# Transformer pass with GLA, MLA, FFN, pooling and sparse attention

A Trainium2 kernel in raw Bass, and a series of changes to it. Each change is traced through the code, then its result is given.

The kernel runs a chain of matrix products, norms, rotations and attention passes, with one instruction stream per engine ordered by semaphores. Weight pieces land by DMA in four `w_raw` slots; for split products ScalarE makes the high part and VectorE the low part (`cut`), each in two slots, and TensorE waits on `cut_lo` before it multiplies. TensorE raises `piece_done` once per piece and fills two alternating PSUM tiles, and `taken` is raised once a tile has been evacuated. Loops over turns repeat a body of two tiles, with wait counts advanced by `per(i, n)`. Attention is a pipeline of units through `bank[0]` to `bank[3]`, with a semaphore for each stage.

## The inputs

The reference program's inputs, by name, type and shape:

~~~text
x: float32 [1, 256, 2048]
c: float32 [1, 2048]
positions: int32 [1, 256]
ada_w: float32 [1, 2048, 12288]
ada_b: float32 [1, 12288]
norm_mix_g: float32 [1, 2048]
w_in: float32 [1, 2048, 11344]
gla_gk_w: float32 [1, 16, 1024]
gla_gk_b: float32 [1, 1024]
gla_onorm_g: float32 [1, 512]
gla_wo: float32 [1, 2048, 2048]
mla_q_norm_g: float32 [1, 512]
mla_wuq: float32 [1, 512, 3072]
mla_kv_norm_g: float32 [1, 512]
mla_wukv: float32 [1, 512, 4096]
mla_wo: float32 [1, 2048, 2048]
w_out: float32 [1, 2048, 2048]
norm_ffn_g: float32 [1, 2048]
ffn_w_in: float32 [1, 2048, 11264]
ffn_w_down: float32 [1, 5632, 2048]
final_norm_g: float32 [2048]
mem_2: float32 [1, 256, 2048]
positions_2: int32 [1, 256]
norm_g_2: float32 [2, 2048]
mem_norm_g_2: float32 [2, 2048]
w_mem_kv_2: float32 [2, 2048, 1024]
w_out_2: float32 [2, 2048, 2048]
a_w_in_2: float32 [1, 2048, 4096]
a_w_pool_2: float32 [1, 4, 384, 384]
a_pool_scale_2: float32 [1, 1536]
b_w_in_2: float32 [1, 2048, 4132]
kv_norm_g_2: float32 [2048]
w_kv_2: float32 [2048, 3072]
cmp_pe_2: float32 [2, 32, 128]
cmp_w1_2: float32 [2, 4096, 256]
cmp_w2_2: float32 [2, 256, 128]
final_g_2: float32 [2048]
~~~

## The kernel

This version passes the check below. Parts that the changes do not touch are left out, as marked.

~~~python
import math
from contextlib import ExitStack
import numpy as np
import concourse.bass as bass
from concourse import mybir
F32 = mybir.dt.float32
F32R = mybir.dt.float32r
I32 = mybir.dt.int32
ALU = mybir.AluOpType
ACT = mybir.ActivationFunctionType
AX = mybir.AxisListType
P = 128
S = 256
TT = S // P
D = 2048
DC = D // P
NT = 512
BLK = NT // P
EPS = 1e-6
GLA_H, GLA_DK, GLA_DV, RANK = 4, 256, 512, 16
LEVELS = 7
MLA_H, NOPE, ROPE, QR, KVR = 16, 128, 64, 512, 512
HALF_H = MLA_H // 2
FFN = 5632
FFN_PARTS = (6, 5)
MEM_H, HD = 4, 128
POOL_W, POOL_G, POOL_GC = 1536, 4, 384
NSA_H, NSA_G = 12, 4
CMP_LEN, CMP_STRIDE, CMP_HID = 32, 16, 256
NCMP = (S - CMP_LEN) // CMP_STRIDE + 1
NEG = -1e30
W_Q, W_K, W_V, W_G = 0, 1024, 2048, 4096
W_GK = 6144
W_CQ = W_GK + RANK
W_CKV = W_CQ + QR
W_KR = W_CKV + KVR
W_GA = W_KR + ROPE
W_GB = W_GA + D
B_Q, B_GL = 0, NSA_H * HD
B_ZQ = B_GL + 3 * NSA_H
B_QM = B_ZQ + NSA_H * HD
B_ZM = B_QM + MEM_H * HD
CONST = {}
# ... lines 44 to 49 left out
CONST_W = _at
GLA_SLOTS = LEVELS + 1
GLA_CONST_W = 3 * GLA_SLOTS * P
VECTORS = {}
# ... lines 54 to 60 left out
VEC_W = _at
def constants():
    t = np.arange(P)
    c = np.zeros((P, CONST_W), np.float32)
    def put(name, a):
        at, w = CONST[name]
        c[:, at:at + w] = a
# ... lines 68 to 70 left out
    for m in range(P):
        rot[(m + 32, m) if m % 64 < 32 else (m - 32, m)] = -1.0 if m % 64 < 32 else 1.0
    put("rot_mla", rot)
    rot = np.zeros((P, P))
    for m in range(32):
        rot[(m + 16, m) if m < 16 else (m - 16, m)] = -1.0 if m < 16 else 1.0
    put("rot_nsa", rot)
    put("causal", np.concatenate([np.zeros((P, P)), np.where(t[None, :] <= t[:, None], 0.0, NEG)], 1))
# ... lines 79 to 98 left out
class Product:
    def __init__(self, name, tiles, kp, kc=4, width=NT, split=True, mode="T", dmas=1):
        self.name, self.tiles, self.kp, self.kc, self.width = name, tiles, kp, kc, width
        self.split, self.mode, self.dmas = split, mode, dmas
        for b in (2, 4):
            if (b * kp) % 4 == 0 and tiles % b == 0:
                break
        self.body, self.turns = (b, tiles // b) if tiles % b == 0 and (b * kp) % 4 == 0 else (tiles, 1)
PRODUCTS = [Product("mem_k0", 1, 4), Product("mem_v0", 1, 4, mode="N"),
            Product("mem_k1", 1, 4), Product("mem_v1", 1, 4, mode="N"),
            Product("ada", 24, 4, split=False),
            Product("gla_q", 2, 4), Product("gla_k", 2, 4), Product("gla_v", 4, 4, mode="N"),
            Product("gla_gk", 1, 1, kc=16, width=RANK, split=False),
            Product("gla_g", 4, 4), Product("gate_a", 4, 4), Product("gla_wo", 4, 4),
            Product("mla_cq", 1, 4), Product("mla_ckv", 1, 4),
            Product("mla_kr", 1, 1, kc=16, width=P, split=False, dmas=2),
            Product("gate_b", 4, 4)]
for _h in range(2):
    PRODUCTS += [Product(f"mla_qn{_h}", 2, 1, dmas=4), Product(f"mla_qr{_h}", 1, 1, dmas=4),
                 Product(f"mla_k{_h}", 2, 1, dmas=4), Product(f"mla_v{_h}", 2, 1, mode="N", dmas=4)]
PRODUCTS += [Product("mla_wo", 4, 4), Product("w_out", 4, 4)]
for _h, _n in enumerate(FFN_PARTS):
    PRODUCTS += [Product(f"ffn_in{_h}", 2 * _n, 4), Product(f"ffn_down{_h}", 4, _n)]
PRODUCTS += [Product("pool_u", 3, 4), Product("pool_zu", 3, 4), Product("pool_qm", 1, 4), Product("pool_zm", 1, 4),
             Product("pool_w", 4, 1, kc=3, width=POOL_GC), Product("pool_out", 4, 4),
             Product("nsa_kc", 1, 4), Product("nsa_vc", 1, 4),
             Product("nsa_ks", 1, 4), Product("nsa_vs", 1, 4, mode="N"),
             Product("nsa_kw", 1, 4), Product("nsa_vw", 1, 4, mode="N"),
             Product("cmp_k1", 1, 4, kc=8, width=CMP_HID, split=False),
             Product("cmp_k2", 1, 1, kc=2, width=HD, split=False),
             Product("cmp_v1", 1, 4, kc=8, width=CMP_HID, split=False),
             Product("cmp_v2", 1, 1, kc=2, width=HD, split=False, mode="C"),
             Product("nsa_q", 3, 4), Product("nsa_gl", 1, 1, kc=16, width=3 * NSA_H, split=False, mode="N"),
             Product("nsa_zq", 3, 4), Product("nsa_qm", 1, 4), Product("nsa_zm", 1, 4),
             Product("nsa_out", 4, 4)]
G = {}
LANDED = []
_in_slot = [0] * 4
_p = _s = _t = 0
for _i, _g in enumerate(PRODUCTS):
    _g.p0, _g.s0, _g.t0 = _p, _s, _t
    for _ in range(_g.tiles * _g.kp):
        _in_slot[len(LANDED) % 4] += 16 * _g.dmas
        LANDED.append(_in_slot[len(LANDED) % 4])
    _p += _g.tiles * _g.kp
    _s += _g.tiles * _g.kp * _g.split
    _t += _g.tiles
    _g.p1, _g.t1 = _p, _t
    _next = PRODUCTS[_i + 1] if _i + 1 < len(PRODUCTS) else None
    _g.ahead = bool(_g.split and _next and _next.split and (_g.turns == 1 or _next.dmas == 1))
    _g.first_ahead = _i > 0 and PRODUCTS[_i - 1].ahead
    G[_g.name] = _g
class Norm:
    def __init__(self, name, n, split=True):
        self.name, self.n, self.split = name, n, split
NORMS = [Norm("mem0", DC), Norm("mem1", DC), Norm("mix", DC)]
NORMS += [Norm(f"gla{h}", GLA_DV // P, split=False) for h in range(GLA_H)]
NORMS += [Norm("cq", QR // P), Norm("ckv", KVR // P), Norm("ffn", DC), Norm("final1", DC, split=False),
          Norm("pool", DC), Norm("kv", DC), Norm("nsa", DC), Norm("final2", DC, split=False)]
N = {}
_a = _c = 0
for _i, _g in enumerate(NORMS):
    _g.k, _g.a0, _g.c0 = _i, _a, _c
    _a += _g.n // 2
    _c += _g.n * _g.split
    N[_g.name] = _g
ROPES = [("mla_kr", 1), ("mla_q0", BLK), ("mla_q1", BLK), ("nsa_ks", BLK), ("nsa_kw", BLK), ("cmp_k", 1), ("nsa_q", NSA_H)]
ROPE0 = {}
_a = 0
for _n, _w in ROPES:
    ROPE0[_n] = _a
    _a += _w
PLAIN_BEFORE = {}
_a = 0
for _g in NORMS:
    PLAIN_BEFORE[_g.name] = _a
    _a += 0 if _g.split else _g.n
STEPS = {"gla_g": 2, "mla_wo": 3, "w_out": 1, "ffn_in0": 2, "ffn_down0": 1, "ffn_in1": 2, "ffn_down1": 1, "pool_w": 3}
STEP0 = {}
_a = 0
for _g in PRODUCTS:
    if _g.name in STEPS:
        STEP0[_g.name] = _a
        _a += STEPS[_g.name] * (_g.tiles // 2 if _g.name.startswith("ffn_in") else _g.tiles)
N_VEC_DMA = sum((a + w - 1) // P - a // P + 1 for a, w in VECTORS.values())
TURNS_BEFORE_OUT = 4
class Steps:
    def __init__(self, eng, sem):
        self.eng, self.sem, self.n = eng, sem, 0
    def wait(self, ins):
        self.n += 1
        ins.then_inc(self.sem, 1)
        self.eng.wait_ge(self.sem, self.n)
def program(nc, A, out):
    with ExitStack() as ctx:
        def sem(name):
            return ctx.enter_context(nc.semaphore(name))
        base = (nc.sbuf_base + 63) // 64 * 64
        arena = ctx.enter_context(nc.sbuf_tensor("arena", [P, (nc.sbuf_usable_end - base - 64) // 4], F32))
        KB = 1024
        RAW, WHI, WLO, XB, HB, OB, BIG, SMALL = (k * KB for k in (0, 32, 48, 64, 80, 112, 144, 192))
        def at(name, off, shape, dt=F32):
            return nc.alloc_sbuf_tensor_at(name, shape, dt, offset=base + off)
# ... lines 202 to 274 left out
        def keep(name, shape, dt=F32):
            off = small[0]
            small[0] += (4 * int(np.prod(shape[1:])) + 31) // 32 * 32
            assert base + small[0] <= nc.sbuf_usable_end, small[0]
            return at(name, off, shape, dt)
# ... lines 280 to 294 left out
        tile_ps = [ctx.enter_context(nc.psum_tensor(f"tile_ps{i}", [P, 1024], F32)) for i in range(2)]
        misc_ps = [ctx.enter_context(nc.psum_tensor(f"misc_ps{i}", [P, 1024], F32)) for i in range(2)]
        bank = [misc_ps[i // 2][:, (i % 2) * 512:(i % 2 + 1) * 512] for i in range(4)]
        def cst(name):
            a, w = CONST[name]
            return const[:, a:a + w]
        def vec(name, i=0, n=1):
            a, _ = VECTORS[name]
            return cols[:, a + i:a + i + n]
# ... lines 304 to 307 left out
        H_OUT = (h_hi, h_lo)
        SCRATCH, SOURCE, DEST, GAIN = {}, {}, {}, {}
        SHIFT = {"mix": mod[:, 0:DC], "ffn": mod[:, 3 * DC:4 * DC]}
# ... lines 311 to 325 left out
        mem_store = [nc.dram_tensor(f"mem_store{i}", (P, 2, 1024), F32, kind="Internal").ap() for i in range(2)]
# ... lines 327 to 342 left out
        tab_arg, tab_ready = sem("tab_arg"), sem("tab_ready")
        rp_rot, rp_done = sem("rp_rot"), sem("rp_done")
        z_ready, z_abs, la_ready = sem("z_ready"), sem("z_abs"), sem("la_ready")
        gl_e, gl_ex, gl_qk, gl_att = sem("gl_e"), sem("gl_ex"), sem("gl_qk"), sem("gl_att")
        gl_red, gl_o, gl_out = sem("gl_red"), sem("gl_o"), sem("gl_out")
        at_s, at_masked, at_max, at_exp = sem("at_s"), sem("at_masked"), sem("at_max"), sem("at_exp")
        at_p, at_t, at_pt, at_o, at_fin = (sem(f"at_{n}") for n in ("p", "t", "pt", "o", "fin"))
        pl_t, pl_hi, pl_lo = sem("pl_t"), sem("pl_hi"), sem("pl_lo")
        zp_ready = sem("zp_ready")
        def rows(w, chunks=None):
            return w.rearrange("(c p) n -> p c n", p=P)
# ... lines 354 to 362 left out
        def plain(w, col):
            return lambda i, tb, g, q: (w[:, g.kc * q:g.kc * (q + 1), bass.ds(i * (g.body * NT) + col + tb * NT, NT)]
                                        if g.turns > 1 else w[:, g.kc * q:g.kc * (q + 1), col + tb * NT:col + tb * NT + NT])
        def ffn_cols(part):
            first = sum(FFN_PARTS[:part]) * NT
            return lambda i, tb, g, q: ffn_in[:, 4 * q:4 * q + 4,
                                              bass.ds(i * (g.body // 2 * NT) + first + tb // 2 * NT + tb % 2 * FFN, NT)]
        def ffn_rows(part):
            c0 = sum(FFN_PARTS[:part]) * BLK
            def src(i, tb, g, q):
                cs = slice(c0 + 4 * q, c0 + 4 * q + 4)
                if g.turns > 1:
                    return ffn_down[:, cs, bass.ds(i * (g.body * NT) + tb * NT, NT)]
                return ffn_down[:, cs, tb * NT:tb * NT + NT]
            return src
        SRC = {"mem_k0": plain(mem_kv[0], 0), "mem_v0": plain(mem_kv[0], NT),
# ... lines 379 to 397 left out
        for hf in range(2):
# ... lines 399 to 404 left out
            SRC[f"ffn_down{hf}"] = ffn_rows(hf)
        def turns(eng, g, peel_last=False):
            if g.turns == 1:
                yield 0, True
                return
            n = g.turns - 1 if peel_last else g.turns
            with eng.Fori(0, n) as i:
                yield i, not peel_last
            if peel_last:
                yield g.turns - 1, True
        def per(i, n):
            return 0 if isinstance(i, int) and i == 0 else i * n
        def all_taken(eng, g):
            for b in range(2):
# ... lines 419 to 421 left out
        def tile_is_done(eng, g, i, tb):
            eng.wait_ge(piece_done, g.p0 + (tb + 1) * g.kp + per(i, g.body * g.kp))
        def last_taken(eng, g, i, tb):
            t = g.t0 + tb - 1
            eng.wait_ge(taken[t % 2], t // 2 + 1 + per(i, g.body // 2))
        def psum_tile(g, tb):
            return tile_ps[(g.t0 + tb) % 2], taken[(g.t0 + tb) % 2]
# ... lines 429 to 465 left out
        UNITS = {"mla0": mla_units(0), "mla1": mla_units(1), "mem_a": mem_units(), "nsa": nsa_units(),
# ... lines 467 to 469 left out
        for name, us in UNITS.items():
            U0[name], FIN0[name] = n_u, n_f
            n_u += len(us)
            n_f += sum(u["last"] for u in us)
            UNITS[name] = us
        block = ctx.enter_context(nc.Block())
        @block.sync
        def _(sp):
# ... lines 478 to 480 left out
            for name, (at0, w) in VECTORS.items():
                v = A[name]
                v = v.rearrange(" ".join(f"a{k}" for k in range(len(v.shape))) + " -> (" +
                                " ".join(f"a{k}" for k in range(len(v.shape))) + ")") if len(v.shape) > 1 else v
                v = v.rearrange("(r p) -> r p", p=P)
# ... lines 486 to 557 left out
        def _(pool):
            for i, name in enumerate(("positions", "positions_2")):
                if i:
                    pool.wait_ge(at_t, U0["mem_a"] + len(UNITS["mem_a"]))
                pool.dma_start(probs[:, 2, :].bitcast(I32), A[name].broadcast_to([P, S])).then_inc(ld_pos, 16)
        @block.tensor
        def _(pe):
            def mm(o, l, r, start, stop):
                return nc.tensor.matmul(o, l, r, start=start, stop=stop, skip_group_check=True)
            def product(name, x_hi, x_lo=None, ready=()):
                g = G[name]
                for s_, v_ in ready:
                    pe.wait_ge(s_, v_)
                for i, _ in turns(pe, g):
                    for tb in range(g.body):
                        ps, tk = psum_tile(g, tb)
                        use = (g.t0 + tb) // 2
                        if use:
                            pe.wait_ge(tk, use + per(i, g.body // 2))
                        for q in range(g.kp):
                            p = g.p0 + tb * g.kp + q
                            if g.split:
                                s_ = g.s0 + tb * g.kp + q
                                pe.wait_ge(cut_lo, s_ + 1 + per(i, g.body * g.kp))
                                slots = [w_hi[s_ % 2], w_lo[s_ % 2]]
                                passes = [(0, x_hi), (1, x_hi), (0, x_lo)]
                            else:
                                pe.wait_ge(landed[p % 4], LANDED[p] + per(i, 16 * g.body * g.kp // 4))
                                slots, passes = [w_raw[p % 4]], [(0, x_hi)] + ([(0, x_lo)] if x_lo else [])
                            w = [t[:, 0:g.kc * g.width].rearrange("p (c n) -> p c n", c=g.kc) for t in slots]
                            for c in range(g.kc):
                                k = q * g.kc + c
                                begin, end = k == 0, k == g.kp * g.kc - 1
                                for a, (wi, xx) in enumerate(passes):
                                    first, final = begin and a == 0, end and a == len(passes) - 1
                                    xk = xx(tb, k)
                                    if g.mode == "T":
                                        n = xk.shape[-1]
                                        pad = 1 if n == 1 else S
                                        for b in range((g.width + P - 1) // P):
                                            m = min(P, g.width - b * P)
                                            last = mm(ps[0:m, b * pad:b * pad + n], w[wi][:, c, b * P:b * P + m], xk,
                                                      first and (b * pad) % 512 == 0, final)
                                    elif g.mode == "N":
                                        for tt in range(TT):
                                            last = mm(ps[:, tt * 512:tt * 512 + g.width],
                                                      xk[:, tt * P:(tt + 1) * P], w[wi][:, c, :], first, final)
                                    else:
                                        for gg in range(NSA_G):
                                            last = mm(ps[0:NCMP, gg * HD:(gg + 1) * HD],
                                                      xk[:, gg * NCMP:(gg + 1) * NCMP], w[wi][:, c, :],
                                                      first and gg == 0, final)
                            last.then_inc(piece_done, 1)
            def of(t, c0=0):
                return lambda tb, k: t[:, c0 + k, :]
# ... lines 613 to 622 left out
            def rotate(name, rot, chunks):
                for j, t in enumerate(chunks):
                    k = ROPE0[name] + j
                    if k >= 2:
                        pe.wait_ge(rp_done, k - 1)
                    mm(bank[1 + k % 2][:, 0:t.shape[-1]], rot, t, True, True).then_inc(rp_rot, 1)
            def attention(name):
                us, u0, f0 = UNITS[name], U0[name], FIN0[name]
                n, fins = len(us), f0
                for s_ in range(n + 3):
                    if s_ < n:
                        u = us[s_]
                        if u0 + s_ >= 2:
                            pe.wait_ge(at_masked, u0 + s_ - 1)
                        for e, (l, r) in enumerate(u["scores"]):
                            last = mm(bank[s_ % 2][:, 0:u["nk"]], l, r, e == 0, e == len(u["scores"]) - 1)
                        last.then_inc(at_s, 1)
                    if 0 <= s_ - 2 < n:
                        e, u = s_ - 2, us[s_ - 2]
                        pe.wait_ge(at_p, u0 + e + 1)
                        if u0 + e:
                            pe.wait_ge(at_pt, u0 + e)
                        for j in range(len(u["v"])):
                            k = min(P, u["nk"] - j * P)
                            last = nc.tensor.transpose(bank[2][0:k, j * P:(j + 1) * P],
                                                       probs[:, (u0 + e) % 3, j * P:j * P + k], ident)
                        last.then_inc(at_t, 1)
                    if 0 <= s_ - 3 < n:
                        e, u = s_ - 3, us[s_ - 3]
                        pe.wait_ge(at_pt, u0 + e + 1)
                        if u["first"] and fins:
                            pe.wait_ge(at_fin, fins)
                        for j, v in enumerate(u["v"]):
                            k = min(P, u["nk"] - j * P)
                            last = mm(bank[3][:, 0:P], v, probs_t[0:k, (u0 + e) % 2, j, :],
                                      u["first"] and j == 0, u["last"] and j == len(u["v"]) - 1)
                        fins += u["last"]
                        last.then_inc(at_o, 1)
# ... lines 661 to 666 left out
            for k in range(8):
                if k % 4 == 0:
                    pe.wait_ge(ld_x if k else ld_mem, 16)
                src = x_rows if k >= 4 else mem_rows
                if k >= 2:
# ... lines 672 to 765 left out
            for hf in range(2):
# ... lines 767 to 773 left out
                all_taken(pe, G[f"mla_v{hf}"])
                pe.wait_ge(rp_done, ROPE0[f"mla_q{hf}"] + BLK)
                attention(f"mla{hf}")
            fin = lambda a: [(at_fin, FIN0[a] + sum(u["last"] for u in UNITS[a]))]
# ... lines 778 to 819 left out
            all_taken(pe, G["nsa_zm"])
            pe.wait_ge(rp_done, ROPE0["nsa_q"] + NSA_H)
            attention("nsa")
            pe.wait_ge(ld_mkv, 64)
# ... lines 824 to 836 left out
        def _(act):
# ... lines 838 to 844 left out
            def product(name, take=None):
                g = G[name]
                if g.split and not g.first_ahead:
                    cut(g, 0, g.s0, g.p0)
                for i, last in turns(act, g, peel_last=g.split and not g.ahead):
                    for tb in range(g.body):
                        if g.split:
                            for q in range(1, g.kp + 1):
                                e = tb * g.kp + q
                                if not (e == g.body * g.kp and last and not g.ahead):
                                    cut(g, i, g.s0 + e, g.p0 + e)
                        if take:
                            ps, tk = psum_tile(g, tb)
                            tile_is_done(act, g, i, tb)
                            take(i, tb, g, ps, tk)
            def copy_to(dst, func=ACT.Copy, scale=1.0, pre=()):
                def take(i, tb, g, ps, tk):
# ... lines 862 to 866 left out
                    src = ps[0:d.shape[0], 0:n]
                    if len(d.shape) == 3:
                        src = src.rearrange("p (a b) -> p a b", a=d.shape[1])
                    elif len(d.shape) == 4:
                        src = src.rearrange("p (a b c) -> p a b c", a=d.shape[1], b=d.shape[2])
                    f(d, src, func, scale=scale).then_inc(tk, 1)
                return take
            def chunks(t):
                return lambda i, tb, g: t[:, bass.ds(per(i, g.body * BLK) + tb * BLK, BLK), :]
            def columns(t):
                return lambda i, tb, g: t[:, :, bass.ds(per(i, g.body * NT) + tb * NT, NT)]
            def norm(name):
# ... lines 879 to 881 left out
                for j in range(n.n // 2):
                    if j >= 2 or n.k:
                        act.wait_ge(nm_acc, n.a0 + j - 1 if j >= 2 else n.a0)
                    f(sq[:, j % 2, :].rearrange("p (a b) -> p a b", a=2), src(slice(2 * j, 2 * j + 2)),
                      ACT.Square).then_inc(nm_sq, 1)
                act.wait_ge(nm_var, n.k + 1)
                f(rstd[:], var[:], ACT.Sqrt).then_inc(nm_std, 1)
                if n.split:
                    tmp, hi = SCRATCH[name][1], DEST[name][0]
                    shift = SHIFT.get(name)
                    for c in range(n.n):
                        act.wait_ge(nm_t, n.c0 + c + 1)
                        f(hi[:, c, :], tmp[:, c % 2, :], ACT.Identity,
                          bias=shift[:, c:c + 1] if shift is not None else 0.0).then_inc(nm_hi, 1)
            def attention(name):
                us, u0 = UNITS[name], U0[name]
                n = len(us)
                for s_ in range(n + 2):
                    if s_ < n:
                        k = u0 + s_
                        p = probs[:, k % 3, 0:us[s_]["nk"]]
                        act.wait_ge(at_max, k + 1)
                        f(p, p, ACT.Exp, bias=stats[:, k % 4:k % 4 + 1],
                          accum_out=stats[:, 4 + k % 4:5 + k % 4]).then_inc(at_exp, 1)
                    if 0 <= s_ - 2 < n:
                        k, u = u0 + s_ - 2, us[s_ - 2]
                        act.wait_ge(at_t, k + 1)
                        if k >= 2:
                            act.wait_ge(at_o, k - 1)
                        nv = len(u["v"])
                        r = min(P, u["nk"])
                        f(probs_t[0:r, k % 2, 0:nv, :], bank[2][0:r, 0:nv * P].rearrange("p (a b) -> p a b", a=nv),
                          ACT.Copy).then_inc(at_pt, 1)
            def tables(k):
                act.wait_ge(tab_arg, k + 1)
                f(rope_sin[:], probs[:, 1, :], ACT.Sin).then_inc(tab_ready, 1)
                f(rope_cos[:], probs[:, 0, :], ACT.Sin, scale=-1.0, bias=half_pi).then_inc(tab_ready, 1)
            for k in range(8):
                if k % 2 == 0:
                    act.wait_ge(turned, k + 1)
                    dst = x if k >= 4 else mem_t
                    f(dst[:, k % 4 * 4:k % 4 * 4 + 4, :], tile_ps[0][:].rearrange("p (a b) -> p a b", a=4),
                      ACT.Copy).then_inc(turn_out[0], 1)
# ... lines 925 to 949 left out
            for k in range(2 * GLA_H):
                for e in (2 * k, 2 * k + 1):
# ... lines 952 to 956 left out
                    f(decay[e % 2][:], misc_ps[e % 2][:].rearrange("p (a b) -> p a b", a=GLA_SLOTS),
                      ACT.Exp).then_inc(gl_ex, 1)
                if k % 2 == 0 and k:
                    hd = k // 2 - 1
                    act.wait_ge(gl_o, hd + 1)
# ... lines 962 to 967 left out
            def silu_g(i, tb, g, ps, tk):
                if tb == 0:
                    act.wait_ge(nm_plain, PLAIN_BEFORE["gla3"] + 4)
                f(gla_tmp[:, tb % 2, :], ps[:], ACT.Silu).then_inc(silu_ready, 1)
# ... lines 972 to 982 left out
            for hf in range(2):
                free = [(piece_done, G["gate_b"].p1)] if hf == 0 else [(at_o, U0["mla0"] + 2 * HALF_H)]
                product(f"mla_qn{hf}", copy_to(lambda i, tb, g: mla_q[:, 4 * tb:4 * tb + 4, :], pre=free))
                product(f"mla_qr{hf}", copy_to(lambda i, tb, g: mla_qr[:, :, :]))
# ... lines 987 to 1019 left out
            norm("kv")
            product("nsa_kc", copy_to(lambda i, tb, g: kc[:, :, :], pre=[(at_fin, FIN0["nsa"])]))
            product("nsa_vc", copy_to(lambda i, tb, g: vc[:, :, :]))
            product("nsa_ks", copy_to(lambda i, tb, g: ks[:, :, :]))
# ... lines 1024 to 1027 left out
            for n_, kv in enumerate("kv"):
                def hid(i, tb, g, ps, tk):
                    f(hidden[:], ps[:, 0:512].rearrange("p (a b) -> p a b", a=2)[:, :, 0:n60],
                      ACT.Silu).then_inc(tk, 1)
                product(f"cmp_{kv}1", hid)
                product(f"cmp_{kv}2", copy_to(lambda i, tb, g: k_cmp[:, :] if kv == "k" else v_cmp[:, :]))
            norm("nsa")
            product("nsa_q", copy_to(chunks(nsa_q)))
            def gate_take(i, tb, g, ps, tk):
                f(gates[:], ps[:].rearrange("p (a b) -> p a b", a=2)[:, :, 0:3 * NSA_H], ACT.Sigmoid).then_inc(tk, 1)
# ... lines 1038 to 1050 left out
        def _(dve):
            v = nc.vector
            own = Steps(dve, dve_step)
            def f32(t):
                return t.bitcast(F32)
            def cut(g, i, s_, p):
                dve.wait_ge(cut_hi, s_ + 1 + per(i, g.body * g.kp))
                v.tensor_tensor(w_lo[s_ % 2][:], w_raw[p % 4][:], f32(w_hi[s_ % 2][:]),
                                ALU.subtract).then_inc(cut_lo, 1)
            def product(name, take=None):
                g = G[name]
                if g.split and not g.first_ahead:
                    cut(g, 0, g.s0, g.p0)
                for i, last in turns(dve, g, peel_last=g.split and not g.ahead):
                    for tb in range(g.body):
                        if g.split:
                            for q in range(1, g.kp + 1):
                                e = tb * g.kp + q
                                if not (e == g.body * g.kp and last and not g.ahead):
                                    cut(g, i, g.s0 + e, g.p0 + e)
                        if take:
                            ps, tk = psum_tile(g, tb)
                            take(i, tb, g, ps, tk)
            def step(i, tb, g, j, ins):
                ins.then_inc(tile_step, 1)
                k = STEPS[g.name]
                dve.wait_ge(tile_step, STEP0[g.name] + k * tb + j + 1 + per(i, k * g.body))
            def in_chunks(t, n=BLK):
                return t.rearrange("p (a b) -> p a b", a=n)
            def some(t, i, tb, g, n=BLK):
                return t[:, bass.ds(per(i, g.body * n) + tb * n, n), :]
            def split_to(i, tb, g, j, src, hi, lo, tk):
                step(i, tb, g, j, v.tensor_copy(hi, src))
                v.tensor_tensor(lo, src, f32(hi), ALU.subtract).then_inc(tk, 1)
            def norm(name):
# ... lines 1086 to 1092 left out
                own.wait(v.reciprocal(rstd[:], rstd[:]))
                if not n.split:
                    for c in range(n.n):
                        v.scalar_tensor_tensor(DEST[name][0][:, c, :], src(c), gain[:, c:c + 1], rstd[:],
# ... lines 1097 to 1100 left out
                for c in range(n.n + 1):
# ... lines 1102 to 1106 left out
                    if c:
                        e = c - 1
                        dve.wait_ge(nm_hi, n.c0 + e + 1)
                        if shift is None:
                            ins = v.tensor_tensor(lo[:, e, :], tmp[:, e % 2, :], f32(hi[:, e, :]), ALU.subtract)
                        else:
                            ins = v.scalar_tensor_tensor(lo[:, e, :], tmp[:, e % 2, :], shift[:, e:e + 1],
                                                         f32(hi[:, e, :]), ALU.add, ALU.subtract)
                        ins.then_inc(nm_lo, 1)
            def rotate(name, chunks, cos=None, sin=None):
                for j, t in enumerate(chunks):
                    k = ROPE0[name] + j
                    n = t.shape[-1] if len(t.shape) == 2 else t.shape[1] * t.shape[2]
                    dve.wait_ge(rp_rot, k + 1)
                    if k:
                        dve.wait_ge(rp_done, k)
                    src = bank[1 + k % 2][:, 0:n]
                    tmp = var[:, 0:n]
                    if len(t.shape) == 3:
                        src, tmp = (a.rearrange("p (a b) -> p a b", a=t.shape[1]) for a in (src, tmp))
                    v.tensor_tensor(tmp, src, sin if sin is not None else rope_sin[:], ALU.mult)
                    own.wait(v.tensor_tensor(t, t, cos if cos is not None else rope_cos[:], ALU.mult))
                    v.tensor_tensor(t, t, tmp, ALU.add).then_inc(rp_done, 1)
                dve.wait_ge(rp_done, k + 1)
            def attention(name):
                us, u0, fins = UNITS[name], U0[name], FIN0[name]
                n = len(us)
                for s_ in range(n + 4):
                    if s_ < n:
                        u, k = us[s_], u0 + s_
                        p = probs[:, k % 3, 0:u["nk"]]
                        dve.wait_ge(at_s, k + 1)
                        if k >= 3:
                            dve.wait_ge(at_t, k - 2)
                        if u["add"] is None:
                            v.tensor_scalar(p, bank[s_ % 2][:, 0:u["nk"]], u["scale"], None, ALU.mult).then_inc(at_masked, 1)
                        else:
                            v.scalar_tensor_tensor(p, bank[s_ % 2][:, 0:u["nk"]], u["scale"], u["add"],
                                                   ALU.mult, ALU.add).then_inc(at_masked, 1)
                        dve.wait_ge(at_masked, k + 1)
                        v.tensor_reduce(stats[:, k % 4:k % 4 + 1], p, AX.X, ALU.max, negate=True).then_inc(at_max, 1)
                    if 0 <= s_ - 1 < n:
                        u, k = us[s_ - 1], u0 + s_ - 1
                        p = probs[:, k % 3, 0:u["nk"]]
                        r = stats[:, 8 + k % 2:9 + k % 2]
                        dve.wait_ge(at_exp, k + 1)
                        own.wait(v.reciprocal(r, stats[:, 4 + k % 4:5 + k % 4]))
                        if u["mul"] is not None:
                            rg = stats[:, 10 + k % 2:11 + k % 2]
                            own.wait(v.tensor_tensor(rg, r, u["gate"], ALU.mult))
                            v.scalar_tensor_tensor(p, p, rg, u["mul"], ALU.mult, ALU.mult).then_inc(at_p, 1)
                        elif u["gate"] is not None:
                            v.tensor_scalar(p, p, r, u["gate"], ALU.mult, ALU.mult).then_inc(at_p, 1)
                        else:
                            v.tensor_scalar(p, p, r, None, ALU.mult).then_inc(at_p, 1)
                    if 0 <= s_ - 4 < n and us[s_ - 4]["last"]:
                        u, k = us[s_ - 4], u0 + s_ - 4
                        dve.wait_ge(at_o, k + 1)
                        hi, lo = o_hi[:, u["chunk"], u["q"]], o_lo[:, u["chunk"], u["q"]]
                        src = bank[3][:, 0:P]
                        if fins:
                            dve.wait_ge(at_fin, fins)
                        fins += 1
                        if u["z"] is not None:
                            own.wait(v.tensor_tensor(var[:, 0:P], src, u["z"], ALU.mult))
                            src = var[:, 0:P]
                        own.wait(v.tensor_copy(hi, src))
                        v.tensor_tensor(lo, src, f32(hi), ALU.subtract).then_inc(at_fin, 1)
            def tables(k):
                dve.wait_ge(ld_pos, 16 * (k + 1))
                pos, a, t = probs[:, 2, :], probs[:, 1, :], probs[:, 0, :]
                own.wait(v.tensor_copy(a, pos.bitcast(I32)))
                own.wait(v.tensor_scalar(a, a, cst(("freq_mla", "freq_nsa")[k]), None, ALU.mult))
                big = 1.5 * 2.0 ** 23
                own.wait(v.tensor_scalar(t, a, 1.0 / (2 * math.pi), big, ALU.mult, ALU.add))
                own.wait(v.tensor_scalar(t, t, -big, None, ALU.add))
                hi = 6.28125
                mid = float(np.float32(round((2 * math.pi - hi) * 2 ** 20) / 2 ** 20))
                for c in (hi, mid, 2 * math.pi - hi - mid):
                    own.wait(v.scalar_tensor_tensor(a, t, -c, a, ALU.mult, ALU.add))
                pi = 3.1415925
                own.wait(v.tensor_scalar(a, a, pi, -pi, ALU.min, ALU.max))
                v.scalar_tensor_tensor(t, a, -1.0, a, ALU.mult, ALU.max).then_inc(tab_arg, 1)
                dve.wait_ge(tab_ready, 2 * k + 2)
# ... lines 1191 to 1195 left out
            for k in range(8):
                if k % 2:
                    dve.wait_ge(turned, k + 1)
                    dst = x if k >= 4 else mem_t
                    v.tensor_copy(dst[:, k % 4 * 4:k % 4 * 4 + 4, :], in_chunks(tile_ps[1][:])).then_inc(turn_out[1], 1)
            dve.wait_ge(ld_const, 16)
# ... lines 1202 to 1231 left out
            for k in range(2 * GLA_H):
# ... lines 1233 to 1245 left out
                dve.wait_ge(gl_att, k + 1)
                if tt == 0 and hd:
                    dve.wait_ge(gl_o, hd)
                sc = tile_ps[0][:].rearrange("p (l i) -> p l i", l=GLA_SLOTS)
# ... lines 1250 to 1265 left out
            def gla_merge(i, tb, g, ps, tk):
                tile_is_done(dve, g, i, tb)
                m = some(merged, i, tb, g)
                v.tensor_tensor(m, m, in_chunks(ps[:]), ALU.mult).then_inc(tk, 1)
            all_taken(dve, G["gate_a"])
            product("gla_wo", gla_merge)
            product("mla_cq")
            product("mla_ckv")
            product("mla_kr")
            product("gate_b")
            all_taken(dve, G["mla_kr"])
            norm("cq")
            norm("ckv")
            rotate("mla_kr", [k_rope[:, :]])
            for hf in range(2):
                product(f"mla_qn{hf}")
                product(f"mla_qr{hf}")
                rotate(f"mla_q{hf}", [mla_qr[:, c, :] for c in range(BLK)])
                product(f"mla_k{hf}")
                product(f"mla_v{hf}")
                attention(f"mla{hf}")
            def both_merge(i, tb, g, ps, tk):
                tile_is_done(dve, g, i, tb)
                last_taken(dve, g, i, tb)
                t = in_chunks(mla_tmp[:])
                step(i, tb, g, 0, v.tensor_tensor(t, in_chunks(ps[:]), some(gate_b, i, tb, g), ALU.mult))
                step(i, tb, g, 1, v.tensor_tensor(t, t, some(merged, i, tb, g), ALU.add))
                split_to(i, tb, g, 2, t, some(h_hi, i, tb, g), some(h_lo, i, tb, g), tk)
            all_taken(dve, G["gate_b"])
            product("mla_wo", both_merge)
            def residual(tmp, part=None):
                def take(i, tb, g, ps, tk):
                    tile_is_done(dve, g, i, tb)
                    xx = some(x, i, tb, g)
                    if part is None:
                        v.tensor_tensor(xx, xx, in_chunks(ps[:]), ALU.add).then_inc(tk, 1)
                        return
                    gate = mod[:, bass.ds(per(i, g.body * BLK) + part * DC + tb * BLK, BLK)].unsqueeze(2)
                    last_taken(dve, g, i, tb)
                    t = in_chunks(tmp)
                    step(i, tb, g, 0, v.tensor_tensor(t, in_chunks(ps[:]), gate.broadcast_to([P, BLK, S]), ALU.mult))
                    v.tensor_tensor(xx, xx, t, ALU.add).then_inc(tk, 1)
                return take
            product("w_out", residual(o_tmp[:, 0, :], 2))
            all_taken(dve, G["w_out"])
            norm("ffn")
            def up(i, tb, g, ps, tk):
                if tb % 2 == 0:
                    return
                if g.name == "ffn_in1":
                    dve.wait_ge(piece_done, G["ffn_down0"].p1)
                tile_is_done(dve, g, i, tb)
                dve.wait_ge(taken[g.t0 % 2], (g.t0 + tb - 1) // 2 + 1 + per(i, g.body // 2))
                t = o_tmp[:, 0, :]
                n = g.body // 2
                k = STEPS[g.name]
                s0 = STEP0[g.name] + k * (tb // 2)
                v.tensor_tensor(t, ps[:], t, ALU.mult).then_inc(tile_step, 1)
                dve.wait_ge(tile_step, s0 + 1 + per(i, k * n))
                at_ = bass.ds(per(i, n * BLK) + tb // 2 * BLK, BLK)
# ... lines 1326 to 1342 left out
                own.wait(v.tensor_tensor(d[:, c0:, sh:], src[:, c0:, sh:], src[:, c0:, 0:S - sh], ALU.add))
                src = d
            for g_ in range(POOL_G):
                cs = slice(3 * g_, 3 * g_ + 3)
                s_ = bufs[g_ % 2]
                a = CONST["pool_head"][0] + 16 * g_
                head = const[:, a:a + 16].unsqueeze(1).broadcast_to([P, 3, 16])
                own.wait(v.tensor_tensor(s_[:, cs, 0:16], s_[:, cs, 0:16], head, ALU.mult))
                ins = v.scalar_tensor_tensor(run_b[:, cs, :], s_[:, cs, :], 0.5 ** (g_ + 1), u_t[:, cs, :],
                                             ALU.mult, ALU.subtract)
                if g_ == POOL_G - 1:
                    ins.then_inc(pl_t, 1)
                else:
                    own.wait(ins)
            product("pool_zu")
            dve.wait_ge(pl_hi, 1)
            v.tensor_tensor(pool_lo[:], run_b[:], f32(pool_hi[:]), ALU.subtract).then_inc(pl_lo, 1)
            product("pool_qm")
            product("pool_zm")
            def pool_take(i, tb, g, ps, tk):
                tile_is_done(dve, g, i, tb)
                last_taken(dve, g, i, tb)
                t = in_chunks(pool_tmp[:], 3)
                a = VECTORS["a_pool_scale_2"][0] + 3 * tb
                scale = cols[:, a:a + 3].unsqueeze(2).broadcast_to([P, 3, S])
                step(i, tb, g, 0, v.tensor_tensor(t, in_chunks(ps[:, 0:3 * S], 3), scale, ALU.mult))
                step(i, tb, g, 1, v.tensor_tensor(t, t, silu_z[:, 3 * tb:3 * tb + 3, :], ALU.mult))
                split_to(i, tb, g, 2, t, o_hi[:, 3 * tb:3 * tb + 3, :], o_lo[:, 3 * tb:3 * tb + 3, :], tk)
            all_taken(dve, G["pool_zm"])
            dve.wait_ge(pl_lo, 1)
            product("pool_w", pool_take)
            attention("mem_a")
            tables(1)
            product("pool_out", residual(None))
            all_taken(dve, G["pool_out"])
            norm("kv")
            for name in ("kc", "vc", "ks", "vs", "kw", "vw"):
                product(f"nsa_{name}")
            all_taken(dve, G["nsa_vw"])
            for n_, (kv, t) in enumerate((("k", kc), ("v", vc))):
                if n_:
                    dve.wait_ge(piece_done, G["cmp_k1"].p1)
                for a in range(2):
# ... lines 1386 to 1418 left out
IN_NAMES = ("x", "c", "positions", "ada_w", "ada_b", "norm_mix_g", "w_in", "gla_gk_w", "gla_gk_b", "gla_onorm_g",
# ... lines 1420 to 1423 left out
def kernel(**inputs):
# ... lines 1425 to 1431 left out
    A = {name[3:]: nc.dram_tensor(name, a.shape, mybir.dt.from_np(a.dtype), kind="ExternalInput").ap()
         for name, a in arrays.items()}
    out = nc.dram_tensor("out", (1, S, D), F32, kind="ExternalOutput").ap()
# ... lines 1435 to 1438 left out
~~~

## The check

Each version is built for the chip and then run in the instruction-level simulator with its race detector on. The run must end, and the outputs must be finite and agree with the reference within bounds. A version can fail by a data race (a PSUM bank conflict among them), a semaphore race, a deadlock, NaN or inf, wrong values, a read of memory that it has not written, or a refusal by the build. The simulator fills memory that was never written with NaN and refuses most reads of bytes that still belong to an earlier tile.

## Change 1, to the kernel above

~~~diff
--- before.py
+++ after.py
@@ -144,9 +144,8 @@
     _s += _g.tiles * _g.kp * _g.split
     _t += _g.tiles
     _g.p1, _g.t1 = _p, _t
-    _next = PRODUCTS[_i + 1] if _i + 1 < len(PRODUCTS) else None
-    _g.ahead = bool(_g.split and _next and _next.split and (_g.turns == 1 or _next.dmas == 1))
-    _g.first_ahead = _i > 0 and PRODUCTS[_i - 1].ahead
+    _g.first_ahead = _i > 0 and _g.split and PRODUCTS[_i - 1].split
+    _g.ahead = _g.split and _i + 1 < len(PRODUCTS) and PRODUCTS[_i + 1].split
     G[_g.name] = _g
 class Norm:
     def __init__(self, name, n, split=True):
@@ -1127,7 +1126,6 @@
                     v.tensor_tensor(tmp, src, sin if sin is not None else rope_sin[:], ALU.mult)
                     own.wait(v.tensor_tensor(t, t, cos if cos is not None else rope_cos[:], ALU.mult))
                     v.tensor_tensor(t, t, tmp, ALU.add).then_inc(rp_done, 1)
-                dve.wait_ge(rp_done, k + 1)
             def attention(name):
                 us, u0, fins = UNITS[name], U0[name], FIN0[name]
                 n = len(us)
~~~

The change sets `ahead` and `first_ahead` by whether neighbouring products are both split, without the test on `turns` and `dmas`, and drops the wait on `rp_done` that ends VectorE's `rotate`. Two things are to be checked: whether the `landed` count awaited for the first piece of `mla_qn0`, cut in `gate_b`'s loop, covers all its DMAs, and whether later accesses to `var` follow `rotate`'s last add.

`gate_b` has 4 tiles of 4 pieces, `body` 2, 2 turns and `p0` 202; `mla_qn0` starts at piece 218 with `dmas=4`. `gate_b.ahead` is now true, so no turn is peeled and one `cut(g, i, g.s0 + e, g.p0 + e)` with `e` 8 serves piece 210 in turn 0 and piece 218 in turn 1, both in slot 2. `LANDED[210]` is 53 × 16 = 848. The call passes only `gate_b`'s `g`, and TensorE's printed `landed` wait shows the step, `16 * g.body * g.kp // 4` = 32, giving 880. Piece 214 brings the slot to 864, and the four DMAs of piece 218 bring it to 928. The wait passes after 16 of their 64, with most of the piece still in flight.

A later `rotate` is still held by `dve.wait_ge(rp_done, k)`, and MLA attention by TensorE's wait on `rp_done`. A writer of `var` that no such wait holds, such as a `norm` behind a rotation, may lose the order that `rotate` gave it, a possible second gap. VectorE's `product("gate_b")` precedes its first `rotate`, so the `landed` fault is met first.

Verdict: it fails with a semaphore race.

Result: the version failed with a semaphore race.

~~~text
SemaphoreRace: Activation (I-17256) waits for semaphore $102 landed2 >= 880, which can be met by SP (I-701) (incremented it to 880) and also by SP (I-704) (incremented it to 928): on hardware the wait may pass after either.
~~~

## Change 2, to the kernel above

~~~diff
--- before.py
+++ after.py
@@ -1164,9 +1164,6 @@
                         dve.wait_ge(at_o, k + 1)
                         hi, lo = o_hi[:, u["chunk"], u["q"]], o_lo[:, u["chunk"], u["q"]]
                         src = bank[3][:, 0:P]
-                        if fins:
-                            dve.wait_ge(at_fin, fins)
-                        fins += 1
                         if u["z"] is not None:
                             own.wait(v.tensor_tensor(var[:, 0:P], src, u["z"], ALU.mult))
                             src = var[:, 0:P]
@@ -1301,7 +1298,6 @@
                         v.tensor_tensor(xx, xx, in_chunks(ps[:]), ALU.add).then_inc(tk, 1)
                         return
                     gate = mod[:, bass.ds(per(i, g.body * BLK) + part * DC + tb * BLK, BLK)].unsqueeze(2)
-                    last_taken(dve, g, i, tb)
                     t = in_chunks(tmp)
                     step(i, tb, g, 0, v.tensor_tensor(t, in_chunks(ps[:]), gate.broadcast_to([P, BLK, S]), ALU.mult))
                     v.tensor_tensor(xx, xx, t, ALU.add).then_inc(tk, 1)
@@ -1361,7 +1357,6 @@
             product("pool_zm")
             def pool_take(i, tb, g, ps, tk):
                 tile_is_done(dve, g, i, tb)
-                last_taken(dve, g, i, tb)
                 t = in_chunks(pool_tmp[:], 3)
                 a = VECTORS["a_pool_scale_2"][0] + 3 * tb
                 scale = cols[:, a:a + 3].unsqueeze(2).broadcast_to([P, 3, S])
~~~

The change removes VectorE's wait on `at_fin` before it evacuates `bank[3]` in `attention`, and the `last_taken` calls in `residual` and `pool_take`. Two things are to be checked: whether each tile's first write to `pool_tmp` is ordered behind the previous tile's subtract in `split_to`, and whether `residual`'s write to `tmp` is ordered behind the previous tile's add into `x`.

`pool_w` has 4 tiles with `kp` 1, all in one turn. At `tb` 0 VectorE first runs `cut` with `e` 1, the only piece of tile 1, and then `pool_take` for tile 0. TensorE's tile 1 therefore needs only `cut_lo` of `g.s0 + 2`, raised before that take, and an older tile's `taken[1]`. Its `piece_done` of `g.p0 + 2` can arrive while tile 0's subtract still reads `pool_tmp`, because `step` waits only through the `tensor_copy`. Queue order does not close this: the Trainium skill's VectorE page calls the drain a start-to-start gap and no data fence. Tile 1's multiply overwrites `pool_tmp` with nothing ordering it behind the subtract.

`w_out` has `kp` 4. Pieces 1 to 3 of each tile are cut after the previous tile's take, and TensorE awaits their `cut_lo`, so `piece_done` covers the add that reads `tmp`. In `attention`, TensorE's `pe.wait_ge(at_fin, fins)` before a group's first product into `bank[3]` reaches VectorE through `at_o`. These two hold; `pool_tmp` races.

Verdict: it fails with a data race.

Result: the version failed with a data race.

~~~text
RaceCondition: Single-core race (core 0)
WRITE(pool_tmp_112) without proper synchronization with prior op READ(pool_tmp_112) which is DVE instruction #996, but this WRITE is only synchronized with DVE instructions through #995.
Prior Instruction I-21165 : DVE TensorTensor wait:S[tile_step]>=57 out=[dt.float32r@o_lo_61_set:[[4096, 128], [1, 768]]] in=[dt.float32@pool_tmp_112_set:[[768, 128], [1, 768]], dt.float32@o_hi_60_set:[[4096, 128], [1, 768]]] op=AluOpType.subtract  update:S[taken0]++1
Current Instruction I-21169 : DVE TensorTensor wait:S[piece_done]>=430 out=[dt.float32@pool_tmp_112_set:[[768, 128], [1, 768]]] in=[dt.float32@tile_ps1_set:[[1024, 128], [1, 768]], dt.float32@cols_128_set+223:[[344, 128], [1, 3], [0, 256]]] op=AluOpType.mult  update:S[tile_step]++1
~~~

## Change 3, to the kernel above

~~~diff
--- before.py
+++ after.py
@@ -1301,7 +1301,6 @@
                         v.tensor_tensor(xx, xx, in_chunks(ps[:]), ALU.add).then_inc(tk, 1)
                         return
                     gate = mod[:, bass.ds(per(i, g.body * BLK) + part * DC + tb * BLK, BLK)].unsqueeze(2)
-                    last_taken(dve, g, i, tb)
                     t = in_chunks(tmp)
                     step(i, tb, g, 0, v.tensor_tensor(t, in_chunks(ps[:]), gate.broadcast_to([P, BLK, S]), ALU.mult))
                     v.tensor_tensor(xx, xx, t, ALU.add).then_inc(tk, 1)
@@ -1361,7 +1360,6 @@
             product("pool_zm")
             def pool_take(i, tb, g, ps, tk):
                 tile_is_done(dve, g, i, tb)
-                last_taken(dve, g, i, tb)
                 t = in_chunks(pool_tmp[:], 3)
                 a = VECTORS["a_pool_scale_2"][0] + 3 * tb
                 scale = cols[:, a:a + 3].unsqueeze(2).broadcast_to([P, 3, S])
~~~

The change removes the `last_taken` call from `residual`, in the branch that scales by `gate`, and from `pool_take`. Two things are to be checked: whether `residual`'s multiply into `tmp` is ordered behind the previous tile's add that reads it, through `cut_lo` and `piece_done`, and whether `pool_take`'s multiply into `pool_tmp` is ordered behind the previous tile's subtract in `split_to`.

`w_out` has 4 tiles of 4 pieces and `s0` 150. VectorE cuts `e` 1 to 4 and then takes tile 0, so the cuts of pieces 5, 6 and 7 are queued behind the add that reads `tmp`. TensorE's last piece of tile 1 waits for `cut_lo` of 158, which the cut of piece 7 raises. VectorE's queue is FIFO and the increment fires on completion, so the `piece_done` that tile 1 awaits covers the add. The second turn's cuts also follow the first turn's last take.

`pool_w` has 4 tiles of one piece. Here the cut at `tb` 0 with `e` 1 already completes tile 1's weights, and it precedes `pool_take` for tile 0. TensorE can finish tile 1 with `cut_lo` of `g.s0 + 2`, while `split_to`'s subtract for tile 0 is still reading `pool_tmp`. The subtract increments `tk` alone, and `step` stops one instruction short of it. VectorE then waits for `cut_hi` of its next cut and for `piece_done` of `g.p0 + 2`, and multiplies into `pool_tmp`: a write unordered against that read.

Verdict: it fails with a data race.

Result: the version failed with a data race.

~~~text
RaceCondition: Single-core race (core 0)
WRITE(pool_tmp_112) without proper synchronization with prior op READ(pool_tmp_112) which is DVE instruction #996, but this WRITE is only synchronized with DVE instructions through #995.
Prior Instruction I-21196 : DVE TensorTensor wait:S[tile_step]>=57 out=[dt.float32r@o_lo_61_set:[[4096, 128], [1, 768]]] in=[dt.float32@pool_tmp_112_set:[[768, 128], [1, 768]], dt.float32@o_hi_60_set:[[4096, 128], [1, 768]]] op=AluOpType.subtract  update:S[taken0]++1
Current Instruction I-21200 : DVE TensorTensor wait:S[piece_done]>=430 out=[dt.float32@pool_tmp_112_set:[[768, 128], [1, 768]]] in=[dt.float32@tile_ps1_set:[[1024, 128], [1, 768]], dt.float32@cols_128_set+223:[[344, 128], [1, 3], [0, 256]]] op=AluOpType.mult  update:S[tile_step]++1
~~~

## Change 4, to the kernel above

~~~diff
--- before.py
+++ after.py
@@ -1164,9 +1164,6 @@
                         dve.wait_ge(at_o, k + 1)
                         hi, lo = o_hi[:, u["chunk"], u["q"]], o_lo[:, u["chunk"], u["q"]]
                         src = bank[3][:, 0:P]
-                        if fins:
-                            dve.wait_ge(at_fin, fins)
-                        fins += 1
                         if u["z"] is not None:
                             own.wait(v.tensor_tensor(var[:, 0:P], src, u["z"], ALU.mult))
                             src = var[:, 0:P]
~~~

The change removes, from VectorE's `attention`, the wait on `at_fin` and the count `fins` that precede each evacuation of `bank[3]`. Two things are to be checked: whether the wait on `at_o` implies, through TensorE's own wait on `at_fin`, that the previous evacuation has finished, and whether `var[:, 0:P]` is rewritten only after the previous subtract into `o_lo` has read it.

Each evacuation of `bank[3]` ends in `v.tensor_tensor(lo, src, f32(hi), ALU.subtract).then_inc(at_fin, 1)`. TensorE keeps its own `fins`, started at `FIN0[name]` and raised once per unit with `u["last"]`, the count that VectorE kept. Before the first product of a group into `bank[3]` it executes `pe.wait_ge(at_fin, fins)`. VectorE evacuates that group after `dve.wait_ge(at_o, k + 1)`, raised by the group's last unit. The Trainium skill's TensorE page says that matmuls complete in program order, so this `at_o` lies behind the first product and its wait. With f evacuations before, `at_o` implies `at_fin` of f, the number VectorE awaited itself. With `fins` 0 there is no earlier evacuation.

When `u["z"]` is set, the multiply writes `var[:, 0:P]`, and the copy and the subtract read it. `own.wait` orders the copy behind the multiply. The next multiply follows the next `at_o`, hence the previous subtract's increment of `at_fin`, which fires after that subtract has read `var`. Across two calls `FIN0` carries the count on, so both places stay ordered.

Verdict: it passes the check.

Result: the version passed the check.

## Change 5, to the kernel above

~~~diff
--- before.py
+++ after.py
@@ -1286,7 +1286,6 @@
                 attention(f"mla{hf}")
             def both_merge(i, tb, g, ps, tk):
                 tile_is_done(dve, g, i, tb)
-                last_taken(dve, g, i, tb)
                 t = in_chunks(mla_tmp[:])
                 step(i, tb, g, 0, v.tensor_tensor(t, in_chunks(ps[:]), some(gate_b, i, tb, g), ALU.mult))
                 step(i, tb, g, 1, v.tensor_tensor(t, t, some(merged, i, tb, g), ALU.add))
~~~

The change removes the `last_taken` call from `both_merge`, so that `tile_is_done` alone precedes the first write to `mla_tmp`. Two things are to be checked: whether `piece_done` for a tile of `mla_wo` implies that the previous tile's subtract in `split_to` has read `mla_tmp`, and whether that order also holds for the first tile of each turn of the loop.

`mla_wo` has 4 tiles of 4 pieces, `body` 2, 2 turns, `p0` 232 and `s0` 134. At each `tb` VectorE cuts `e` = `tb * g.kp + q` for `q` 1 to 4, then calls `both_merge`. Pieces 5, 6 and 7 of tile 1 are thus cut behind tile 0's subtract. TensorE waits for `cut_lo` of 142 before piece 7, and only then can `piece_done` reach 240, which `tile_is_done` awaits. The Trainium skill's PSUM page calls VectorE's queue strict FIFO, with attached increments firing on completion, so that count covers the subtract reading `mla_tmp`.

At the second turn's first tile, pieces 9 to 11 are cut after the first turn's last take; TensorE needs `cut_lo` of 146 before `piece_done` reaches 244. At the first turn, pieces 1 to 3 are cut behind `attention("mla1")` on VectorE, and `cut_lo` of 138 covers it. The removed call awaited tile 69 of `mla_v1`; TensorE's `all_taken(pe, G[f"mla_v{hf}"])` stands ahead of that attention, whose `at_s` VectorE has awaited. Every first write keeps its order.

Verdict: it passes the check.

Result: the version passed the check.

## Change 6, to the kernel above

~~~diff
--- before.py
+++ after.py
@@ -1301,7 +1301,6 @@
                         v.tensor_tensor(xx, xx, in_chunks(ps[:]), ALU.add).then_inc(tk, 1)
                         return
                     gate = mod[:, bass.ds(per(i, g.body * BLK) + part * DC + tb * BLK, BLK)].unsqueeze(2)
-                    last_taken(dve, g, i, tb)
                     t = in_chunks(tmp)
                     step(i, tb, g, 0, v.tensor_tensor(t, in_chunks(ps[:]), gate.broadcast_to([P, BLK, S]), ALU.mult))
                     v.tensor_tensor(xx, xx, t, ALU.add).then_inc(tk, 1)
~~~

The change removes the `last_taken` call from the branch of `residual` that scales by `gate`, leaving `tile_is_done` before the multiply into `tmp`. Two things are to be checked: whether `piece_done` for a tile implies that the previous tile's add into `x` has finished reading `tmp`, and whether the first tile's write to `tmp` in each product follows all earlier accesses to that buffer.

`w_out` has 4 tiles of 4 pieces, `p0` 248, `s0` 150 and `body` 2. At each `tb` VectorE cuts pieces 1 to 3 of that tile and piece 0 of the next, then calls `take`. The cuts of pieces 5 to 7 are queued behind tile 0's add, which reads `tmp`. TensorE awaits `cut_lo` of 158 before piece 7, and `piece_done` of 256 for tile 1 follows. VectorE's queue is FIFO and its increments fire on completion, so the add has finished. In the second turn, pieces 9 to 11 are likewise cut behind tile 1's add.

For the first tile the removed call awaited tile 73, the last of `mla_wo`, raised by the VectorE subtract that ends `both_merge`. Pieces 1 to 3 of `w_out` are cut behind it, and `piece_done` of 252 needs `cut_lo` of 154, so this subtract and all VectorE work before it are done. `ffn_down0` and `ffn_down1`, with 6 and 5 pieces, cut 5 and 4 of each tile behind the preceding take. The multiply into `tmp` stays ordered throughout.

Verdict: it passes the check.

Result: the version passed the check.
